# A change to a kernel

A Trainium2 kernel in raw Bass. Each change is traced through the code before it is run; then its result is given, and at the end why.

## The inputs

From the reference program:

~~~python
D_MODEL = 2048
BATCH = 1
SEQ = 256
DEPTH = 1
CHUNK = 64
Q_BLOCK = 128
FOX_HEADS = 8
FOX_HEAD_DIM = 128
DIFF_HEADS = 8
DIFF_QK_DIM = 64
DIFF_HEAD_DIM = 2 * DIFF_QK_DIM
ROPE_DIM = DIFF_QK_DIM // 4
ROPE_THETA = 500000.0
D_FF = 5504
CONV_WIDTH = 3
EPS = 1e-6
NEG_INF = -1e30
FOX_W = FOX_HEADS * FOX_HEAD_DIM
DIFF_W = DIFF_HEADS * DIFF_HEAD_DIM
MIX_W = FOX_W + DIFF_W
IN_COLS = 3 * FOX_W + FOX_HEADS + 3 * DIFF_W
kernel_name = "hybrid_fox_diffattn_convffn"
_drawn_inputs = setup_inputs
def setup_inputs(seed: int = 0) -> dict:
    key = jax.random.key(seed)
    ks = jax.random.split(key, 20)
    f32 = jnp.float32
    nrm = lambda k, shape, s: jax.random.normal(k, shape, f32) * s
    gain = lambda k, shape: 1.0 + 0.02 * jax.random.normal(k, shape, f32)
    return {
        "x": jax.random.normal(ks[0], (BATCH, SEQ, D_MODEL), f32),
        "norm1_g": gain(ks[1], (DEPTH, D_MODEL)),
        "w_in": nrm(ks[2], (DEPTH, D_MODEL, IN_COLS), D_MODEL ** -0.5),
        "b_forget": 3.0 + 0.5 * jax.random.normal(ks[3], (DEPTH, FOX_HEADS), f32),
        "fox_q_g": gain(ks[4], (DEPTH, FOX_HEAD_DIM)),
        "fox_k_g": gain(ks[5], (DEPTH, FOX_HEAD_DIM)),
        "diff_q_g": gain(ks[6], (DEPTH, DIFF_QK_DIM)),
        "diff_k_g": gain(ks[7], (DEPTH, DIFF_QK_DIM)),
        "lam_q1": nrm(ks[8], (DEPTH, DIFF_QK_DIM), 0.1),
        "lam_k1": nrm(ks[9], (DEPTH, DIFF_QK_DIM), 0.1),
        "lam_q2": nrm(ks[10], (DEPTH, DIFF_QK_DIM), 0.1),
        "lam_k2": nrm(ks[11], (DEPTH, DIFF_QK_DIM), 0.1),
        "diff_subln_g": gain(ks[12], (DEPTH, DIFF_HEAD_DIM)),
        "w_out": nrm(ks[13], (DEPTH, MIX_W, D_MODEL), MIX_W ** -0.5),
        "norm2_g": gain(ks[14], (DEPTH, D_MODEL)),
        "w_up": nrm(ks[15], (DEPTH, D_MODEL, 2 * D_FF), D_MODEL ** -0.5),
        "conv_w": nrm(ks[16], (DEPTH, CONV_WIDTH, 2 * D_FF), CONV_WIDTH ** -0.5),
        "conv_b": nrm(ks[17], (DEPTH, 2 * D_FF), 0.02),
        "w_down": nrm(ks[18], (DEPTH, D_FF, D_MODEL), D_FF ** -0.5),
    }
def setup_inputs(seed=0):
    import zlib
    import numpy as np
    out = dict(_drawn_inputs(seed))
    spreads = {}
    factors = {'norm1_g': 2.754,
     'fox_q_g': 8.0,
     'fox_k_g': 8.0,
     'diff_q_g': 4.749,
     'diff_k_g': 5.14,
     'lam_k1': 8.0,
     'lam_q2': 8.0,
     'diff_subln_g': 5.8,
     'norm2_g': 4.179,
     'conv_b': 4.385}
    for name, (base, spread) in spreads.items():
        noise = np.random.default_rng([zlib.crc32(name.encode()), seed]).standard_normal(out[name].shape)
        drawn = base * np.exp(spread * noise) if base else spread * noise
        out[name] = __import__('jax').numpy.asarray(drawn.astype(out[name].dtype))
    for name, factor in factors.items():
        out[name] = (out[name] * factor).astype(out[name].dtype)
    return out
~~~

## The kernel

This version passes the check below. Parts that the changes do not touch are left out, as marked.

~~~python
from contextlib import ExitStack
import numpy as np
import concourse.bass as bass
from concourse import mybir
F32 = mybir.dt.float32
F32R = mybir.dt.float32r
ALU = mybir.AluOpType
ACT = mybir.ActivationFunctionType
AX_X = mybir.AxisListType.X
P = 128
S, D, F = 256, 2048, 5504
H = 8
HD = 128
HEADS = 2 * H
M = S // P
KT = D // P
FT = F // P
QKV = 3 * HD
CHUNK, ROPE_HALF, DQK = 64, 8, 64
# ... lines 20 to 22 left out
RING = 4
PW = 1024
W0 = 2 * (QKV + H)
W1 = 2 * QKV
WARM_UP = 11
XW = 2 * S
IN_PIECES = 8 * HEADS
BATCH = 4
FULL = FT // BATCH
LAST = FT - FULL * BATCH
OUT_PIECES, UP_PIECES, DOWN_PIECES = KT * KT // 8, (FULL + 1) * KT, FT * KT // 8
OUT0 = IN_PIECES
UP0 = OUT0 + OUT_PIECES
UP_LAST0 = UP0 + FULL * KT
DOWN0 = UP0 + UP_PIECES
UW, LW = BATCH * P, LAST * P
UB = S + 2
# ... lines 40 to 43 left out
SROW = P + S
# ... lines 45 to 47 left out
R_DG, R_BF, R_LAM, R_FG, R_END = np.cumsum([0, 8 * 2 * ROPE_HALF // 2, M * H, 4 * DQK, 2 * HD]).tolist()
V_G1, V_G2, V_SG, V_DQ, V_DK, V_CW, V_END = np.cumsum([0, KT, KT, 1, 1, 1, 8 * FT]).tolist()
B_T, B_S, B_O = 4, 5, 7
UP_BANKS = [[2, 3, 6, 7], [0, 1, 4, 5]]
OUT_BANKS = [0, 1, 6, 3] + [4, 5, 0, 1] * 3
PAIR = [(h, b) for b in range(3) for h in (0, 1)] + [(0, 3)] + [(h, c - h) for c in range(4, 8) for h in (0, 1)] + [(1, 7)]
# ... lines 54 to 62 stand in the diff
FORGET_AT = dict(scale=0, logits=0, exp=1, log=2, turn=3)
# ... lines 64 to 69 stand in the diff
        def sem(name):
            return ctx.enter_context(nc.semaphore(name))
        ps = ctx.enter_context(nc.psum_tensor("ps", [P, 8 * 512], F32))
        raw = sb("raw", RING * PW)
        w_hi = sb("w_hi", RING * PW, F32R)
# ... lines 75 to 87 left out
        with ExitStack() as att:
            def sa(name, cols, dt=F32, parts=P):
                return sb(name, cols, dt, parts, att)
# ... lines 91 to 95 left out
            row = sa("row", R_END)
            ones_row = sa("ones_row", S, F32, H)
            warm_r = sa("warm_r", 512, F32R)
            qkv = sa("qkv", 3 * M * QKV)
            sq = sa("sq", M * 2 * HD)
            qn = sa("qn", 2 * M * 2 * HD)
            ss, ss2, rs, rsg, nt8 = [sa(n, 8) for n in ("ss", "ss2", "rs", "rsg", "nt8")]
# ... lines 103 to 113 left out
            rl = sa("rl", 4)
# ... lines 115 to 119 left out
            cT = sa("cT", S, F32, H)
            cq = sa("cq", M * H)
            sg = sa("sg", 1)
            with ExitStack() as early:
                xtok = sb("xtok", M * D, stack=early)
# ... lines 125 to 130 stand in the diff
            qkT = sa("qkT", 512)
            qnT = sa("qnT", 512)
# ... lines 133 to 140 left out
        raw_landed = [sem(f"raw_landed{s}") for s in range(RING)]
# ... lines 142 to 155 left out
        hi_ready, split_done, piece_used = sem("hi_ready"), sem("split_done"), sem("piece_used")
        evac_done, z_evac = sem("evac_done"), sem("z_evac")
# ... lines 158 to 164 stand in the diff
        pt_done, pT_ready, pv_done = sem("pt_done"), sem("pT_ready"), sem("pv_done")
        osq_done, oturn_done, ors_done, onorm_done = sem("osq_done"), sem("oturn_done"), sem("ors_done"), sem("onorm_done")
        mixhi_done, mixlo_done = sem("mixhi_done"), sem("mixlo_done")
# ... lines 168 to 179 left out
        def bank(b, lo=0, n=512):
            return ps[:, b * 512 + lo:b * 512 + lo + n]
        def f32(ap):
# ... lines 183 to 188 stand in the diff
            return slot(raw, g % RING, w)
        def first_landed(g):
            return ahead_landed[g - RING] if RING <= g < RING + AHEAD else raw_landed[g % RING]
# ... lines 192 to 209 left out
        def x1_block(o, m, blk, at=0, n=BLOCK):
# ... lines 211 to 214 left out
        def _(sp):
# ... lines 216 to 221 left out
            for g, (h, b) in enumerate(PAIR):
# ... lines 223 to 226 left out
                if g and h == 0:
                    sp.dma_start(first_raw(g, W0), w0_d[b]).then_inc(first_landed(g), 16)
                if h == 1:
                    sp.dma_start(first_raw(g, W1), win_d[b * P:(b + 1) * P, :]).then_inc(first_landed(g), 16)
            for c in range(4):
                m, k = divmod(c, 2)
                sp.dma_start(xtok[:, c * PW:(c + 1) * PW], xtok_d[m][:, k * PW:(k + 1) * PW]).then_inc(xtok_landed[c], 16)
            sp.dma_start(row[:, 0:R_FG], row_d[0:1, 0:R_FG].partition_broadcast(P)).then_inc(row_landed, 16)
            def in_pieces(i):
                for b in range(RING):
                    sp.wait_ge(split_done, i * RING + (b - RING + 1))
                    sp.dma_start(slot(raw, b, W1), win_d[bass.ds(i * (RING * P) + (b - 8) * P, P), :]
                                 ).then_inc(raw_landed[b], 16)
            sp.dma_start(const[:, 0:C_EARLY], const_d[:, 0:C_EARLY]).then_inc(const_landed, 16)
            with sp.Fori(4, 15) as i:
                in_pieces(i)
            sp.wait_ge(c_ready, 1)
            sp.dma_start(c_d, cT[:]).then_inc(c_stored, 16)
            sp.dma_start(row[:, R_FG:R_END], row_d[0:1, R_FG:R_END].partition_broadcast(P)).then_inc(fox_landed, 16)
            sp.dma_start(const[:, C_FM:C_FM + P], const_d[:, C_EARLY:C_EARLY + P]).then_inc(fox_landed, 16)
            in_pieces(15)
            in_pieces(16)
            sp.wait_ge(c_stored, 16)
# ... lines 250 to 257 stand in the diff
                    for b in range(RING):
# ... lines 259 to 265 stand in the diff
                sp.wait_ge(split_done, g - RING + 1)
                sp.dma_start(slot(raw, g % RING), wrest_d[(g - IN_PIECES) * P:(g - IN_PIECES + 1) * P, :]
                             ).then_inc(raw_landed[g % RING], 16)
            def store(count, o, m, blk, at=0, n=BLOCK):
                sp.wait_ge(o_done, count)
                c = o * PW + blk * BLOCK + at
                sp.dma_start(out_d[m * P:(m + 1) * P, c:c + n], x1_block(o, m, blk, at, n)).then_inc(stored, 16)
# ... lines 273 to 278 left out
            sp.wait_ge(stored, 16 * 9)
        @block.tensor
        def _(pe):
# ... lines 282 to 295 left out
            def transposes(f, p, kind):
                pe.wait_ge(normed if kind == "fox" else rope_done, f)
                for i in range(2 * M):
                    qk, m = i // M, i % M
                    c = (p * M + m) * 2 * HD + qk * HD
# ... lines 301 to 307 stand in the diff
                        w = (qb + 1) * P
# ... lines 309 to 314 stand in the diff
                for i in range(3):
# ... lines 316 to 322 stand in the diff
                if kind == "fox":
                    pe.matmul(bank(B_O, 0, S), v[0], pT[:, 0:S], start=True, stop=False, skip_group_check=True)
                    pe.matmul(bank(B_O, P, P), v[1], pT[:, S:SROW], start=False, stop=True,
                              skip_group_check=True).then_inc(pv_done, 1)
                    return
                pe.matmul(bank(B_O, 0, P), pT[:, 0:P], v[0], start=True, stop=True, skip_group_check=True)
                pe.matmul(bank(B_O, P, P), pT[:, P:S], v[0], start=False, stop=False, skip_group_check=True)
                pe.matmul(bank(B_O, P, P), pT[:, S:SROW], v[1], start=False, stop=True,
                          skip_group_check=True).then_inc(pv_done, 1)
# ... lines 332 to 342 left out
            def attention_steps(f, p, kind, b, at):
# ... lines 344 to 350 stand in the diff
                    values(f, p, kind)
            def projection(f, par, b):
                pe.wait_ge(split_done, f * 8 + (b + 1))
                if b == 0:
                    pe.wait_ge(evac_done, f * 4 - 4)
                for k2 in range(2):
                    last = mm3_tokens(par, QKV, 2 * b + k2, b % RING, k2)
                last.then_inc(piece_used, 1)
            def frame(f, par, kind, at=None, trail=False, late=False, forget=False, spill=False):
                for b in range(8):
# ... lines 361 to 368 stand in the diff
                        pe.wait_ge(c_ready, 1)
                    attention_steps(f, 1 - par, kind, b, at)
                    if forget and b == FORGET_AT["turn"]:
                        forget_turn()
# ... lines 373 to 376 left out
            for g, (h, b) in enumerate(PAIR):
                for k2 in range(2):
                    if g < HALVED and k2 == 0:
                        pe.wait_ge(lo_first, g + 1)
                    else:
                        pe.wait_ge(split_done, g + 1)
# ... lines 383 to 401 left out
            for b in range(8):
# ... lines 403 to 405 left out
                if b == 3:
                    out_transposes(1)
                    pe.wait_ge(pT_ready, 2)
                    transposes(3, 0, "diff")
                if b == 4:
                    values(2, 1, "diff")
                    scores(3, "diff")
                if b == 6:
                    out_transposes(2)
                if b == 7:
# ... lines 416 to 423 stand in the diff
            frame(HEADS - 1, 1, "fox", BLOCK_AT, spill=True)
            for b in range(8):
                pe.wait_ge(split_done, OUT0 + b + 1)
                for t in (0, 1, 2, 4, 5, 6, 3, 7) if b == 0 else range(8):
                    kt, n = 2 * b + t // 4, t % 4
                    if b == 0 and t == 0:
                        pe.wait_ge(evac_done, 4 * (HEADS - 1))
                    if b == 0 and t == 3:
                        pe.wait_ge(evac_done, 4 * HEADS)
                    if kt >= KT - 2 and n == 0:
                        pe.wait_ge(mixlo_done, kt + 1)
# ... lines 435 to 440 stand in the diff
            for n in range(4, KT):
                if n >= 6:
                    pe.wait_ge(x1_done, n - 5 if n < 8 else n - 3)
                for b in range(2):
                    g = 8 + 2 * (n - 4) + b
                    pe.wait_ge(split_done, OUT0 + g + 1)
# ... lines 447 to 451 left out
            def up_piece(nb, k, banks, w):
                pe.wait_ge(split_done, nb * KT + (UP0 + k + 1))
# ... lines 454 to 523 left out
        def _(act):
# ... lines 525 to 538 left out
            def evacuate(used, par, slot_, scale=True):
# ... lines 540 to 544 left out
                for m in range(M):
                    act.activation(qkv[:, (slot_ * M + m) * QKV:(slot_ * M + m + 1) * QKV], bank(2 * par + m, 0, QKV),
                                   ACT.Copy, scale=scales[m]).then_inc(evac_done, 1)
            def guess_rsqrt(y, x, x_ready, ln_done, guess, count):
                act.wait_ge(x_ready, count)
                act.activation(y, x, ACT.Ln).then_inc(ln_done, 1)
# ... lines 551 to 571 stand in the diff
                    for qb in range(2):
                        lo, n = c * SROW + qb * P, P * (1 + qb)
                        i = 2 * c + qb
                        last = act.activation(s_sb[:, lo:lo + n], s_sb[:, lo:lo + n], ACT.Exp, bias=nmx[:, i:i + 1],
# ... lines 576 to 582 stand in the diff
                    act.activation(pT[:, S:SROW], bank(B_T, S, P), ACT.Copy, scale=r1[:, 1:2]).then_inc(pT_ready, 1)
                    return
                act.activation(pT[:], bank(B_T, 0, SROW), ACT.Copy).then_inc(pT_ready, 1)
            def mix_hi(f, kind):
                act.wait_ge(pv_done if kind == "fox" else oturn_done, f)
                if kind == "fox":
                    src, scale = bank(B_O, 0, S), 1.0
                else:
                    src, scale = bank(B_O, S, S), sg[:]
                act.activation(part(tile(mixed, f - 1, 2 * S, 2 * S), 0), by_half(src), ACT.Copy,
                               scale=scale).then_inc(mixhi_done, 1)
            def out_sums(f):
                act.wait_ge(pv_done, f)
# ... lines 596 to 601 left out
            def attention_steps(f, kind, b, at):
                if b == at.get("turn"):
                    copy_qkT(f, kind)
                if b == at["scores"]:
                    exps(f, kind)
                if b == at.get("probs"):
                    copy_pT(f)
                if b == at.get("values") and kind == "fox":
                    mix_hi(f, kind)
# ... lines 611 to 628 left out
            def head_norm(f, kind):
                n = 4 if kind == "fox" else 8
# ... lines 631 to 656 stand in the diff
                        forget_steps(b)
            def first_pair(g):
                h, b = PAIR[g]
                if g < HALVED:
                    half = (W1 if h else W0) // 2
                    for k in range(2):
# ... lines 663 to 666 left out
                        else:
                            act.wait_ge(raw_landed[g], 16)
                        act.activation(slot(w_hi, g, half, k * half), slot(raw, g, half, k * half),
                                       ACT.Copy).then_inc(hi_ready if k else hi_first, 1)
# ... lines 671 to 700 left out
                    exps(2, "diff")
# ... lines 702 to 712 left out
                    exps(1, "diff")
# ... lines 714 to 718 left out
            for b in range(8):
# ... lines 720 to 732 left out
                if b == 4:
                    out_sums(2)
                    out_guess(2)
                    exps(3, "diff")
                if b == 5:
                    mix_hi(2, "diff")
# ... lines 739 to 750 stand in the diff
                act.wait_ge(x1_done, n + 1)
                act.activation(part(tile(xs, n, 2 * S, 2 * S), 0), by_half(tile(xT, n)), ACT.Copy,
                               scale=tile(vec, n, 1, 1, V_G2)).then_inc(x1hi_done, 1)
# ... lines 754 to 759 stand in the diff
            def out_split(g):
                split_hi(OUT0 + g, g % RING, OUT0 // RING + 1 + g // RING)
# ... lines 762 to 783 left out
            def move_up(pb, c, par, w):
                i, jj = divmod(c, 4)
# ... lines 786 to 791 left out
                src = utT[32 * i:32 * (i + 1), 0:2 * n * P].rearrange("p (m n j t) -> p m n j t", m=M, n=n, j=4)[:, :, :, jj]
                dst = uT[32 * jj:32 * (jj + 1), par * 2 * BATCH * UB:(par * 2 * BATCH + n) * UB].rearrange("p (n q) -> p n q", q=UB)
                dst = dst[:, :, 2:UB].rearrange("p n (m t) -> p m n t", m=M)[:, :, :, 32 * i:32 * (i + 1)]
# ... lines 795 to 880 left out
            def move_block(i, jj):
                src = x1_t[32 * i:32 * (i + 1), :].rearrange("p (n m t) -> p m n t", n=KT, m=M)[:, :, :, 32 * jj:32 * (jj + 1)]
                dst = x1_tok[32 * jj:32 * (jj + 1), :].rearrange("p (m n d) -> p m n d", n=KT, m=M)[:, :, :, 32 * i:32 * (i + 1)]
# ... lines 884 to 891 left out
        def _(dve):
# ... lines 893 to 902 left out
            def newton(out, x, y, t, guess, count, sq_done, half_done, done):
                dve.wait_ge(guess, count)
                dve.tensor_tensor(t, y, y, ALU.mult).then_inc(sq_done, 1)
                dve.wait_ge(sq_done, count)
                dve.scalar_tensor_tensor(out=t, in0=x, scalar=-0.5, in1=t, op0=ALU.mult, op1=ALU.mult).then_inc(half_done, 1)
                dve.wait_ge(half_done, count)
                dve.scalar_tensor_tensor(out=out, in0=t, scalar=1.5, in1=y, op0=ALU.add, op1=ALU.mult).then_inc(done, 1)
# ... lines 910 to 914 left out
            def norm_stats(f, kind, unscaled=False):
# ... lines 916 to 920 left out
                if unscaled:
# ... lines 922 to 924 left out
                                                 eps_q[:, m:m + 1], None, ALU.add)
# ... lines 926 to 932 stand in the diff
                newton(rs[:, 0:n], ss2[:, 0:n], rsg[:, 0:n], nt8[:, 0:n], rstd_guess, f, rstd_sq, rstd_half, rstd_done)
                dve.wait_ge(rstd_done, f)
                dve.wait_ge(evac_done, f * 4)
                if kind == "diff":
                    for m in range(M):
                        src = qkv[:, (v * M + m) * QKV:(v * M + m) * QKV + 2 * HD].rearrange("p (n w) -> p n w", w=w)
                        by = rs[:, m * 4:(m + 1) * 4].unsqueeze(2).to_broadcast([P, 4, w])
                        to = qn[:, (p * M + m) * 2 * HD:(p * M + m + 1) * 2 * HD].rearrange("p (n w) -> p n w", w=w)
                        last = dve.tensor_tensor(to, src, by, ALU.mult)
                    last.then_inc(normed, 1)
                    return
                if isinstance(f, int) and f == H + 1:
                    dve.wait_ge(fox_ready, 1)
# ... lines 946 to 960 stand in the diff
                    dve.wait_ge(head_bias, f)
                dve.wait_ge(s_done, f)
                n = 2 if kind == "fox" else 4
                for i in range(n):
                    c, lo, w = i // 2, (i % 2) * P, P * (1 + i % 2)
                    add = hbias[:, lo:lo + w] if kind == "fox" else const[:, C_DM + lo:C_DM + lo + w]
                    last = dve.tensor_tensor_reduce(out=s_sb[:, c * SROW + lo:c * SROW + lo + w], in0=bank(B_S + c, lo, w),
                                                    in1=add, scale=1.0, scalar=NEG, op0=ALU.add, op1=ALU.max,
                                                    accum_out=mx[:, i:i + 1])
# ... lines 970 to 983 stand in the diff
                dve.scalar_tensor_tensor(out=tile(le, f % 2, M, M), in0=lsum[:, 0:2], scalar=EPS, in1=lsum[:, 0:2], op0=ALU.mult,
                                         op1=ALU.mult)
                dve.wait_ge(recip_done, f)
                if first:
                    dve.wait_ge(lam_ready, 1)
                dve.scalar_tensor_tensor(out=rll[:], in0=lsum[:, 0:2], scalar=lams[:, 1:2], in1=rl[:, 2:4], op0=ALU.mult,
                                         op1=ALU.mult).then_inc(lrecip_done, 1)
                dve.wait_ge(lrecip_done, f)
                for qb in range(2):
                    lo, w = qb * P, P * (1 + qb)
                    last = dve.scalar_tensor_tensor(out=pd[:, lo:lo + w], in0=s_sb[:, SROW + lo:SROW + lo + w],
# ... lines 995 to 1000 stand in the diff
                                         op1=ALU.add).then_inc(ors_in, 1)
# ... lines 1002 to 1007 left out
            def mix_lo(f, kind):
                dve.wait_ge(mixhi_done, f)
                mxt = tile(mixed, f - 1, 2 * S, 2 * S)
                if kind == "fox":
                    dve.tensor_tensor(part(mxt, 1), by_half(bank(B_O, 0, S)), part(f32(mxt), 0),
                                      ALU.subtract).then_inc(mixlo_done, 1)
                else:
                    dve.scalar_tensor_tensor(out=part(mxt, 1), in0=by_half(bank(B_O, S, S)), scalar=sg[:],
                                             in1=part(f32(mxt), 0), op0=ALU.mult, op1=ALU.subtract).then_inc(mixlo_done, 1)
            def forget_bias(f):
                first = isinstance(f, int) and f == H + 1
# ... lines 1019 to 1021 left out
                for qb in range(2):
                    lo, w = qb * P, P * (1 + qb)
                    last = dve.scalar_tensor_tensor(out=hbias[:, lo:lo + w], in0=tile(cbc, f - (H + 1), w),
                                                    scalar=tile(cq, f - (H + 1), 1, M, qb),
                                                    in1=const[:, C_FM + lo:C_FM + lo + w], op0=ALU.subtract,
                                                    op1=ALU.add)
# ... lines 1028 to 1038 stand in the diff
                if kind == "fox" and b == 0:
                    forget_bias(f)
                if trail and b == TRAIL_AT["sums"]:
# ... lines 1042 to 1046 left out
            def parameters():
# ... lines 1048 to 1050 left out
                dve.scalar_tensor_tensor(out=qsc[:], in0=vec[:, V_DQ:V_DQ + 1], scalar=float(DQK) ** 0.5,
                                         in1=vec[:, V_DK:V_DK + 1], op0=ALU.mult, op1=ALU.mult).then_inc(gains_ready, 1)
# ... lines 1053 to 1072 left out
            def forget_logits():
                dve.wait_ge(z_evac, M)
                dve.tensor_tensor(z_part(1), z_part(0), row[:, R_BF:R_BF + M * H], ALU.add).then_inc(z_step, 1)
                dve.wait_ge(z_step, 1)
                dve.tensor_scalar(z_part(3), z_part(1), -1.0, None, ALU.mult).then_inc(z_step, 1)
# ... lines 1078 to 1087 left out
            def split_next(f, b, w=W1):
                split_lo(f * 8 + (b + 4), b % RING, w)
            def forget_steps(b):
                if b == FORGET_AT["logits"]:
# ... lines 1092 to 1109 stand in the diff
                        forget_steps(b)
            def first_pair(g):
# ... lines 1112 to 1114 left out
                if g < HALVED:
                    half = (W1 if h else W0) // 2
                    for k in range(2):
# ... lines 1118 to 1120 left out
                        dve.tensor_tensor(slot(w_lo, g, half, k * half), slot(raw, g, half, k * half),
                                          f32(slot(w_hi, g, half, k * half)),
                                          ALU.subtract).then_inc(split_done if k else lo_first, 1)
# ... lines 1124 to 1167 left out
            for b in range(8):
                if b == 4:
                    out_stats(2)
                    dve.wait_ge(p_ready, 2)
                    row_maxima(3, "diff")
                    norm_o(2)
                if b == 5:
                    dve.wait_ge(pt_done, 2)
# ... lines 1176 to 1184 left out
                    norm_o(1)
                split_next(3, b)
# ... lines 1187 to 1198 stand in the diff
                dve.tensor_tensor(u, by_parity(bank(b, S, S)), by_half(tile(xT, n)), ALU.add).then_inc(xu_done, 1)
                dve.wait_ge(xu_done, n + 1)
                dve.tensor_tensor(by_half(tile(xT, n)), by_parity(bank(b, 0, S)), u, ALU.add).then_inc(x1_done, 1)
            def x1_lo(n):
                dve.wait_ge(x1hi_done, n + 1)
                xst = tile(xs, n, 2 * S, 2 * S)
                dve.scalar_tensor_tensor(out=part(xst, 1), in0=by_half(tile(xT, n)), scalar=tile(vec, n, 1, 1, V_G2),
                                         in1=part(f32(xst), 0), op0=ALU.mult,
                                         op1=ALU.subtract).then_inc(h2_ready, 1)
            for b in range(8):
                before_split(HEADS, "fox", b, OUT_AT)
                split_lo(OUT0 + b + 4, b % RING)
                if b == 1:
                    mix_lo(HEADS - 1, "fox")
                after_split(HEADS, "fox", b, OUT_AT)
            dve.wait_ge(piece_used, OUT0 + 8)
            def out_split(g):
                split_lo(OUT0 + g, g % RING)
            def out_tile(n):
                if n >= 4:
                    dve.wait_ge(piece_used, OUT0 + 2 * n + 2)
# ... lines 1220 to 1401 left out
def lay_out(x, norm1_g, w_in, b_forget, fox_q_g, fox_k_g, diff_q_g, diff_k_g, lam_q1, lam_k1, lam_q2, lam_k2,
# ... lines 1403 to 1437 left out
    turn = 2 * ROPE_HALF
    row = np.concatenate([dq[:turn], dq[:turn], dk[:turn], dk[:turn], b_forget[0], b_forget[0],
                          lam_q1[0], lam_k1[0], lam_q2[0], lam_k2[0], fox_q_g[0], fox_k_g[0]])[None]
    def turned(g, fill):
# ... lines 1442 to 1447 left out
    return dict(xT=f(xT), xtok=f(np.asarray(x)[0].reshape(M, P, D)), w0=f(head(0)), win=f(win), wrest=f(np.concatenate([out0, out1, up, down])), const=f(const),
                row=f(row), vec=f(vec))
# ... lines 1450 to 1459 left out
~~~

## The check

Each version is built for the chip and then run in the instruction-level simulator with its race detector on. The run must end, and the outputs must be finite and agree with the reference within bounds. A version can fail by a data race, a semaphore race, a deadlock, NaN or inf, wrong values, a read of memory that it has not written, or a refusal by the build. The simulator fills memory that was never written with NaN and refuses most reads of bytes that still belong to an earlier tile.

## Change 1, to the kernel above

~~~diff
--- before.py
+++ after.py
@@ -54,9 +54,8 @@
 X_BEFORE = (2, 4, 6, 7, 9, 11, 13)
 HALVED, AHEAD = 4, 8
 PAIR_END0 = PAIR.index((0, 7)) + 1
-BLOCK_AT = dict(scores=5, probs=7)
-MOVES = {1: (0, 4), 2: (4, 9), 3: (9, 14), 4: (14, 16)}
-FOX1_AT = dict(turn=2, scores=3, probs=6, values=7)
+BLOCK_AT = dict(scores=6)
+QK0, P_STOP = H + 1, HEADS - 1
 DIFF_AT = dict(turn=2, scores=3, probs=6, values=7)
 TRAIL_AT = dict(sums=1, norm=2, turn=4, hi=5, lo=6)
 CONV_TAIL = {11 + 3 * t: (FULL - 1, t, BATCH) for t in range(BATCH)} | {28 + 3 * t: (FULL, t, LAST) for t in range(LAST)}
@@ -64,6 +63,8 @@
 OUT_AT = dict(turn=1, scores=2, probs=4, values=5)
 def hybrid_layer_kernel(nc, xT_d, xtok_d, w0_d, win_d, wrest_d, const_d, row_d, vec_d, out_d):
     c_d = nc.dram_tensor("c_scratch", (H, S), F32, kind="Internal").ap()
+    qk_d = nc.dram_tensor("qk_scratch", (P, 2 * S), F32, kind="Internal").ap()
+    p_d = nc.dram_tensor("p_scratch", (P, SROW), F32, kind="Internal").ap()
     with ExitStack() as ctx:
         def sb(name, cols, dt=F32, parts=P, stack=ctx):
             return stack.enter_context(nc.sbuf_tensor(name, [parts, cols], dt))
@@ -125,6 +126,7 @@
             cbc = sa("cbc", H * S)
             s_sb = sa("s_sb", 2 * SROW)
             pd = sa("pd", SROW)
+            pdT = sa("pdT", SROW)
             pT = sa("pT", SROW)
             osq = sa("osq", S)
             on = sa("on", S)
@@ -158,7 +160,8 @@
         sumsq_done, rstd_half, rstd_done, normed = sem("sumsq_done"), sem("rstd_half"), sem("rstd_done"), sem("normed")
         gains_ready, gained = sem("gains_ready"), sem("gained")
         rope_prod, rope_done, trig_ready = sem("rope_prod"), sem("rope_done"), sem("trig_ready")
-        qk_turned = sem("qk_turned")
+        qk_turned, qk_stored, qk_landed = sem("qk_turned"), sem("qk_stored"), sem("qk_landed")
+        p_turned, p_stored, pT_landed = sem("p_turned"), sem("p_stored"), sem("pT_landed")
         tp_done, qkT_ready, s_done = sem("tp_done"), sem("qkT_ready"), sem("s_done")
         rowmax_done, negmax_done, exp_done = sem("rowmax_done"), sem("negmax_done"), sem("exp_done")
         recip_done, lrecip_done, map2_done, p_ready = sem("recip_done"), sem("lrecip_done"), sem("map2_done"), sem("p_ready")
@@ -183,6 +186,10 @@
             return ap.bitcast(F32)
         def slot(t, s, n=PW, at=0):
             return t[:, s * PW + at:s * PW + at + n]
+        def blocks_counted(f):
+            return f - (QK0 - 1)
+        def pe_turned(f):
+            return f - max(0, min(f, P_STOP - 1) - (QK0 - 1))
         def first_raw(g, w):
             if RING <= g < RING + AHEAD:
                 return raw_ahead[:, (g - RING) * W0:(g - RING) * W0 + w]
@@ -250,8 +257,52 @@
             sp.dma_start(cbc[:], c_d.rearrange("h s -> (h s)").partition_broadcast(P)).then_inc(cbc_landed, 16)
             sp.dma_start(cq[:], c_d.rearrange("h (m p) -> p (h m)", p=P), allow_slow_non_contiguous=True
                          ).then_inc(cq_landed, 16)
-            with sp.Fori(17, IN_PIECES // RING) as i:
+            with sp.Fori(17, 2 * QK0 + 1) as i:
                 in_pieces(i)
+            def one_piece(g):
+                sp.wait_ge(split_done, g - RING + 1)
+                if g < IN_PIECES:
+                    sp.dma_start(slot(raw, g % RING, W1), win_d[(g - 8) * P:(g - 7) * P, :]).then_inc(raw_landed[g % RING], 16)
+                else:
+                    sp.dma_start(slot(raw, g % RING), wrest_d[(g - IN_PIECES) * P:(g - IN_PIECES + 1) * P, :]
+                                 ).then_inc(raw_landed[g % RING], 16)
+            def store_p(f):
+                sp.wait_ge(p_turned, blocks_counted(f))
+                if f > QK0:
+                    sp.wait_ge(pT_landed, 64 * blocks_counted(f - 1))
+                sp.dma_start(p_d, pdT[:]).then_inc(p_stored, 16)
+            def load_pT(f):
+                sp.wait_ge(p_stored, 16 * blocks_counted(f))
+                sp.wait_ge(pv_done, f - 1)
+                for j in range(4):
+                    src = p_d[:, j * 3 * 32:(j + 1) * 3 * 32].rearrange("(i r) c -> r i c", i=4)
+                    sp.dma_start(pT[32 * j:32 * (j + 1), :].rearrange("r (i c) -> r i c", i=4), src).then_inc(pT_landed, 16)
+            def store_qk(f):
+                sp.wait_ge(qk_turned, blocks_counted(f))
+                if f > QK0:
+                    sp.wait_ge(qk_landed, 64 * blocks_counted(f - 1))
+                sp.dma_start(qk_d, qnT[:]).then_inc(qk_stored, 16)
+            def load_qkT(f):
+                sp.wait_ge(qk_stored, 16 * blocks_counted(f))
+                sp.wait_ge(s_done, f - 1)
+                for j in range(4):
+                    src = qk_d[:, j * 4 * 32:(j + 1) * 4 * 32].rearrange("(i r) c -> r i c", i=4)
+                    sp.dma_start(qkT[32 * j:32 * (j + 1), :].rearrange("r (i c) -> r i c", i=4), src).then_inc(qk_landed, 16)
+            one_piece(8 * QK0 + 4)
+            one_piece(8 * QK0 + 5)
+            for f in range(QK0, HEADS):
+                one_piece(8 * f + 6)
+                if f > QK0:
+                    store_p(f - 1)
+                    load_pT(f - 1)
+                store_qk(f)
+                one_piece(8 * f + 7)
+                one_piece(8 * f + 8)
+                load_qkT(f)
+                for g in range(8 * f + 9, 8 * f + 14):
+                    one_piece(g)
+            one_piece(OUT0 + 6)
+            one_piece(OUT0 + 7)
             sp.dma_start(vec[:, V_CW:V_END], vec_d[:, V_CW:V_END]).then_inc(conv_landed, 16)
             def rest_pieces(first, stop, w):
                 with sp.Fori(first // RING, stop // RING) as i:
@@ -259,7 +310,7 @@
                         sp.wait_ge(split_done, i * RING + (b - RING + 1))
                         sp.dma_start(slot(raw, b, w), wrest_d[bass.ds(i * (RING * P) + (b - IN_PIECES) * P, P), 0:w]
                                      ).then_inc(raw_landed[b], 16)
-            rest_pieces(IN_PIECES, UP_LAST0, PW)
+            rest_pieces(OUT0 + 8, UP_LAST0, PW)
             rest_pieces(UP_LAST0, DOWN0, 2 * LW)
             rest_pieces(DOWN0, ALL_PIECES, PW)
             for g in range(ALL_PIECES // RING * RING, ALL_PIECES):
@@ -301,7 +352,7 @@
                     last = pe.transpose(bank(B_T, i * P, P), qn[:, c:c + HD], ident)
                 last.then_inc(tp_done, 1)
             def scores(f, kind):
-                pe.wait_ge(qkT_ready, f)
+                pe.wait_ge(qkT_ready, H + 1 if isinstance(f, int) and f == HEADS else f)
                 rows = [slice(0, P)] if kind == "fox" else [slice(c * DQK, (c + 1) * DQK) for c in range(2)]
                 for qb in range(M):
                     for c, r in enumerate(rows):
@@ -309,6 +360,21 @@
                         last = pe.matmul(bank(B_S + c, qb * P, w), qkT[r, qb * P:(qb + 1) * P], qkT[r, S:S + w], start=True,
                                          stop=True, skip_group_check=True)
                 last.then_inc(s_done, 1)
+            def block_scores(f):
+                pe.wait_ge(qk_landed, f * 64 - 64 * (QK0 - 1))
+                turned = qkT[:].rearrange("p (u m n) -> p n m u", m=M, n=2)
+                for qb in range(M):
+                    last = pe.matmul(bank(B_S, qb * P, (qb + 1) * P), turned[:, 0, qb], turned[:, 1, 0:qb + 1], start=True,
+                                     stop=True, skip_group_check=True)
+                last.then_inc(s_done, 1)
+            def block_values(f, p):
+                pe.wait_ge(pT_landed, f * 64 - 64 * (QK0 - 1))
+                pe.wait_ge(mixlo_done, f - 1)
+                v = [qkv[:, (p * M + m) * QKV + 2 * HD:(p * M + m + 1) * QKV] for m in range(M)]
+                turned = pT[:].rearrange("p (i s t) -> p s i t", i=4, s=3)
+                pe.matmul(bank(B_O, 0, S), v[0], turned[:, 0:2], start=True, stop=False, skip_group_check=True)
+                pe.matmul(bank(B_O, P, P), v[1], turned[:, 2], start=False, stop=True,
+                          skip_group_check=True).then_inc(pv_done, 1)
             def prob_transposes(f, kind):
                 pe.wait_ge(p_ready, f)
                 src = s_sb if kind == "fox" else pd
@@ -316,7 +382,7 @@
                     last = pe.transpose(bank(B_T, i * P, P), src[:, i * P:(i + 1) * P], ident)
                 last.then_inc(pt_done, 1)
             def values(f, p, kind, first=False):
-                pe.wait_ge(pT_ready, f)
+                pe.wait_ge(pT_ready, pe_turned(f))
                 if not first:
                     pe.wait_ge(mixlo_done, f - 1)
                 v = [qkv[:, (p * M + m) * QKV + 2 * HD:(p * M + m + 1) * QKV] for m in range(M)]
@@ -344,7 +410,10 @@
                 if b == at.get("turn"):
                     transposes(f, p, kind)
                 if b == at["scores"]:
-                    scores(f, kind)
+                    if at is BLOCK_AT:
+                        block_scores(f)
+                    else:
+                        scores(f, kind)
                 if b == at.get("probs"):
                     prob_transposes(f, kind)
                 if b == at.get("values"):
@@ -361,8 +430,8 @@
                     projection(f, par, b)
                     if late and b == 1:
                         values(f - 1, par, "diff")
-                    if spill and b == 1:
-                        values(f - 1, par, "fox")
+                    if spill and b == 4:
+                        block_values(f - 1, par)
                     if trail and b == TRAIL_AT["turn"]:
                         out_transposes(f - 1)
                     if forget and b == at["probs"]:
@@ -416,8 +485,8 @@
                     prob_transposes(3, "diff")
             for f in range(4, H + 1):
                 frame(f, f % 2, "diff", DIFF_AT, trail=True, late=f == 4, forget=f == 5)
-            frame(H + 1, 1, "fox", FOX1_AT, trail=True)
-            frame(H + 2, 0, "fox", BLOCK_AT)
+            frame(H + 1, 1, "fox", BLOCK_AT, trail=True)
+            frame(H + 2, 0, "fox", BLOCK_AT, spill=True)
             with pe.Fori(H // 2 + 1, H - 1) as i:
                 frame(i * 2 + 1, 1, "fox", BLOCK_AT, spill=True)
                 frame(i * 2 + 2, 0, "fox", BLOCK_AT, spill=True)
@@ -435,6 +504,8 @@
                     mxt = mixed[:, kt * 2 * S:(kt + 1) * 2 * S]
                     last = mm3_features(OUT_BANKS[n], b % RING, t, mxt, kt == 0, kt == KT - 1)
                 last.then_inc(piece_used, 1)
+                if b == 0:
+                    prob_transposes(HEADS - 1, "fox")
                 if b == 1:
                     values(HEADS - 1, 0, "fox")
                 attention_steps(HEADS, 1, "fox", b, OUT_AT)
@@ -551,21 +622,12 @@
                 act.wait_ge(ln_done, count)
                 act.activation(y, y, ACT.Exp, scale=-0.5).then_inc(guess, 1)
             def copy_qkT(f, kind):
-                act.wait_ge(tp_done, H + 2 if isinstance(f, int) and f == HEADS else f)
+                act.wait_ge(tp_done, H + 1 if isinstance(f, int) and f == HEADS else f)
                 if kind == "fox":
                     act.activation(qkT[:], bank(B_T), ACT.Copy).then_inc(qkT_ready, 1)
                     return
                 act.activation(qkT[:, 0:S], bank(B_T, 0, S), ACT.Copy, scale=qsc[:])
                 act.activation(qkT[:, S:2 * S], bank(B_T, S, S), ACT.Copy).then_inc(qkT_ready, 1)
-            def move_qk(f, c):
-                i, jj = divmod(c, 4)
-                if c == 0:
-                    act.wait_ge(qk_turned, f - (H + 1))
-                src = qnT[32 * i:32 * (i + 1), :].rearrange("p (m n j t) -> p m n j t", m=M, n=2, j=4)[:, :, :, jj]
-                dst = qkT[32 * jj:32 * (jj + 1), :].rearrange("p (n m t) -> p m n t", n=2, m=M)[:, :, :, 32 * i:32 * (i + 1)]
-                last = act.activation(dst, src, ACT.Copy)
-                if c == 15:
-                    last.then_inc(qkT_ready, 1)
             def exps(f, kind):
                 act.wait_ge(negmax_done, f)
                 for c in range(1 if kind == "fox" else 2):
@@ -576,7 +638,7 @@
                                               accum_out=lsum[:, i:i + 1])
                 last.then_inc(exp_done, 1)
             def copy_pT(f, unscaled=False):
-                act.wait_ge(pt_done, f)
+                act.wait_ge(pt_done, pe_turned(f))
                 if unscaled:
                     act.wait_ge(r1_ready, 1)
                     act.activation(pT[:, 0:S], bank(B_T, 0, S), ACT.Copy, scale=r1[:, 0:1])
@@ -631,26 +693,15 @@
                 guess_rsqrt(rsg[:, 0:n], ss2[:, 0:n], rstd_in, rstd_ln, rstd_guess, f)
             def split_next(f, b, w=W1):
                 split_hi(f * 8 + (b + 4), b % RING, f * 2 + (2 + b // 4), w)
-            def frame(f, par, kind, next_kind, at=None, trail=False, last=False, forget=False, blocks=False, spill=False):
+            def frame(f, par, kind, next_kind, at=None, trail=False, last=False, forget=False, spill=False):
                 for b in range(8):
                     if b == 7:
                         evacuate(f * 8 + 8, par, par)
-                        if blocks:
-                            copy_pT(f)
-                        if next_kind == "diff":
-                            head_norm(f + 1, next_kind)
+                        head_norm(f + 1, next_kind)
                     split_next(f, b, PW if last and b >= 4 else W1)
-                    if b == 7 and next_kind == "fox":
-                        head_norm(f + 1, next_kind)
-                    if spill and b == 1:
+                    if spill and b == 4:
                         mix_hi(f - 1, "fox")
-                    if blocks:
-                        for c in range(*MOVES.get(b, (0, 0))):
-                            move_qk(f, c)
-                        if b == at["scores"]:
-                            exps(f, kind)
-                    else:
-                        attention_steps(f, kind, b, at)
+                    attention_steps(f, kind, b, at)
                     if trail:
                         trailing_steps(f, b)
                     if forget:
@@ -739,12 +790,12 @@
             act.wait_ge(z_raw, 1)
             for f in range(4, H + 1):
                 frame(f, f % 2, "diff", "diff" if f < H else "fox", DIFF_AT, trail=True, forget=f == 5)
-            frame(H + 1, 1, "fox", "fox", FOX1_AT, trail=True)
-            frame(H + 2, 0, "fox", "fox", BLOCK_AT, blocks=True)
+            frame(H + 1, 1, "fox", "fox", BLOCK_AT, trail=True)
+            frame(H + 2, 0, "fox", "fox", BLOCK_AT, spill=True)
             with act.Fori(H // 2 + 1, H - 1) as i:
-                frame(i * 2 + 1, 1, "fox", "fox", BLOCK_AT, blocks=True, spill=True)
-                frame(i * 2 + 2, 0, "fox", "fox", BLOCK_AT, blocks=True, spill=True)
-            frame(HEADS - 1, 1, "fox", "fox", BLOCK_AT, last=True, blocks=True, spill=True)
+                frame(i * 2 + 1, 1, "fox", "fox", BLOCK_AT, spill=True)
+                frame(i * 2 + 2, 0, "fox", "fox", BLOCK_AT, spill=True)
+            frame(HEADS - 1, 1, "fox", "fox", BLOCK_AT, last=True, spill=True)
             def x1_parts(n, par, first=False):
                 if not first:
                     act.wait_ge(x1sum_done, n - 1)
@@ -754,6 +805,8 @@
                 act.activation(sqt[:, par * S:(par + 1) * S], tile(xT, n), ACT.Square).then_inc(x1sq_done, 1)
             for b in range(8):
                 split_hi(OUT0 + b + 4, b % RING, OUT0 // RING + 2 + b // 4)
+                if b == 0:
+                    copy_pT(HEADS - 1)
                 if b == 1:
                     mix_hi(HEADS - 1, "fox")
                 attention_steps(HEADS, "fox", b, OUT_AT)
@@ -926,7 +979,7 @@
                     last.then_inc(rstd_in, 1)
                 else:
                     dve.tensor_scalar(ss2[:, 0:n], ss[:, 0:n], float(w * EPS), None, ALU.add).then_inc(rstd_in, 1)
-            def norm_apply(f, p, kind, v=None):
+            def norm_apply(f, p, kind, v=None, blocks=False):
                 n = 4 if kind == "fox" else 8
                 w = 2 * M * HD // n
                 v = p if v is None else v
@@ -946,15 +999,22 @@
                 for m in range(M):
                     for j in range(2):
                         src = qkv[:, (p * M + m) * QKV + j * w:(p * M + m) * QKV + (j + 1) * w]
+                        gain = row[:, R_FG + j * w:R_FG + (j + 1) * w]
                         i = m * 2 + j
-                        last = dve.scalar_tensor_tensor(
-                            out=qn[:, (p * 2 * M + i) * w:(p * 2 * M + i + 1) * w], in0=src, scalar=rs[:, i:i + 1],
-                            in1=row[:, R_FG + j * w:R_FG + (j + 1) * w], op0=ALU.mult, op1=ALU.mult)
+                        to = qn[:, (p * 2 * M + i) * w:(p * 2 * M + i + 1) * w]
+                        if blocks:
+                            src, gain = [a.rearrange("p (j t) -> p j t", j=4) for a in (src, gain)]
+                            to = qn[:, p * 2 * M * w:(p + 1) * 2 * M * w].rearrange("p (j n t) -> p n j t", j=4, n=2 * M)[:, i]
+                        last = dve.scalar_tensor_tensor(out=to, in0=src, scalar=rs[:, i:i + 1], in1=gain, op0=ALU.mult,
+                                                        op1=ALU.mult)
                 last.then_inc(normed, 1)
             def turn_qk(f, p):
                 dve.wait_ge(normed, f)
-                dve.wait_ge(qkT_ready, f - 1)
-                dve.transpose(qnT[:], qn[:, p * 2 * M * HD:(p + 1) * 2 * M * HD]).then_inc(qk_turned, 1)
+                if not (isinstance(f, int) and f == QK0):
+                    dve.wait_ge(qk_stored, f * 16 - 16 * QK0)
+                turned = qnT[:].rearrange("p (j t c) -> p j c t", j=4, c=2 * M)
+                dve.transpose(turned, qn[:, p * 2 * M * HD:(p + 1) * 2 * M * HD].rearrange("p (j c t) -> p j c t", j=4, c=2 * M)
+                              ).then_inc(qk_turned, 1)
             def row_maxima(f, kind):
                 dve.wait_ge(chunk_ready, 1)
                 if kind == "fox":
@@ -970,14 +1030,18 @@
                 last.then_inc(rowmax_done, 1)
                 dve.wait_ge(rowmax_done, f)
                 dve.tensor_scalar(nmx[:, 0:n], mx[:, 0:n], -1.0, None, ALU.mult).then_inc(negmax_done, 1)
-            def normalise(f, kind, first=False):
+            def normalise(f, kind, first=False, blocks=False):
                 dve.wait_ge(exp_done, f)
                 if kind == "fox":
                     dve.reciprocal(rl[:, 0:2], lsum[:, 0:2]).then_inc(recip_done, 1)
                     dve.wait_ge(recip_done, f)
                     for qb in range(2):
                         lo, w = qb * P, P * (1 + qb)
-                        last = dve.tensor_scalar(s_sb[:, lo:lo + w], s_sb[:, lo:lo + w], rl[:, qb:qb + 1], None, ALU.mult)
+                        src = to = s_sb[:, lo:lo + w]
+                        if blocks:
+                            src = src.rearrange("p (s j t) -> p s j t", j=4, t=32)
+                            to = pd[:].rearrange("p (j s t) -> p s j t", j=4, s=3)[:, qb:2 * qb + 1]
+                        last = dve.tensor_scalar(to, src, rl[:, qb:qb + 1], None, ALU.mult)
                     last.then_inc(p_ready, 1)
                     return
                 dve.reciprocal(rl[:, 2:4], lsum[:, 2:4]).then_inc(recip_done, 1)
@@ -995,6 +1059,11 @@
                                                     scalar=rll[:, qb:qb + 1], in1=s_sb[:, lo:lo + w], op0=ALU.mult,
                                                     op1=ALU.add)
                 last.then_inc(p_ready, 1)
+            def turn_p(f):
+                dve.wait_ge(p_ready, f)
+                if not (isinstance(f, int) and f == QK0):
+                    dve.wait_ge(p_stored, f * 16 - 16 * QK0)
+                dve.transpose(pdT[:], pd[:]).then_inc(p_turned, 1)
             def out_stats(f):
                 dve.wait_ge(osq_done, f)
                 dve.scalar_tensor_tensor(out=oms[:], in0=oss[:], scalar=1.0 / HD, in1=tile(le, f % 2, M, M), op0=ALU.mult,
@@ -1028,11 +1097,11 @@
                 last.then_inc(head_bias, H + 1 if first else 1)
             def z_part(i):
                 return z[:, i * M * H:(i + 1) * M * H]
-            def before_split(f, kind, b, at, trail=False):
+            def before_split(f, kind, b, at, trail=False, p_blocks=False):
                 if b == at["scores"]:
                     row_maxima(f, kind)
                 if b == at["scores"] + 1:
-                    normalise(f, kind)
+                    normalise(f, kind, blocks=p_blocks)
                 if trail and b == TRAIL_AT["lo"]:
                     mix_lo(f - 1, "diff")
             def after_split(f, kind, b, at, trail=False):
@@ -1092,18 +1161,21 @@
                     forget_logits()
                 if b == FORGET_AT["turn"]:
                     forget_sums()
-            def frame(f, p, kind, next_kind, at=None, trail=False, last=False, forget=False, turn=False, spill=False):
+            def frame(f, p, kind, next_kind, at=None, trail=False, last=False, forget=False, turn=False, spill=False,
+                      p_blocks=False):
                 for b in range(8):
-                    before_split(f, kind, b, at, trail)
+                    before_split(f, kind, b, at, trail, p_blocks)
                     if b == 7:
                         norm_stats(f + 1, next_kind)
-                        norm_apply(f + 1, 1 - p, next_kind)
+                        if p_blocks:
+                            turn_p(f)
+                        norm_apply(f + 1, 1 - p, next_kind, blocks=turn)
                         if turn:
                             turn_qk(f + 1, 1 - p)
                     if forget and b == FORGET_AT["log"]:
                         forget_log()
                     split_next(f, b, PW if last and b >= 4 else W1)
-                    if spill and b == 1:
+                    if spill and b == 4:
                         mix_lo(f - 1, "fox")
                     after_split(f, kind, b, at, trail)
                     if forget:
@@ -1187,12 +1259,13 @@
                 if b == 2:
                     mix_lo(1, "diff")
             for f in range(4, H + 1):
-                frame(f, 1 - f % 2, "diff", "diff" if f < H else "fox", DIFF_AT, trail=True, forget=f == 5)
-            frame(H + 1, 0, "fox", "fox", FOX1_AT, trail=True, turn=True)
-            frame(H + 2, 1, "fox", "fox", BLOCK_AT, turn=True)
+                frame(f, 1 - f % 2, "diff", "diff" if f < H else "fox", DIFF_AT, trail=True, forget=f == 5,
+                      turn=f == H)
+            frame(H + 1, 0, "fox", "fox", BLOCK_AT, trail=True, turn=True, p_blocks=True)
+            frame(H + 2, 1, "fox", "fox", BLOCK_AT, turn=True, spill=True, p_blocks=True)
             with dve.Fori(H // 2 + 1, H - 1) as i:
-                frame(i * 2 + 1, 0, "fox", "fox", BLOCK_AT, turn=True, spill=True)
-                frame(i * 2 + 2, 1, "fox", "fox", BLOCK_AT, turn=True, spill=True)
+                frame(i * 2 + 1, 0, "fox", "fox", BLOCK_AT, turn=True, spill=True, p_blocks=True)
+                frame(i * 2 + 2, 1, "fox", "fox", BLOCK_AT, turn=True, spill=True, p_blocks=True)
             frame(HEADS - 1, 0, "fox", "fox", BLOCK_AT, last=True, spill=True)
             def x1_tile(n, b, par):
                 u = by_half(xu[:, par * S:(par + 1) * S])
~~~

### Trace

1. The diff, hunk by hunk.
- Tables: `BLOCK_AT` is `scores=6` only; `MOVES` and `FOX1_AT` go; `QK0` = 9, `P_STOP` = 15.
- DRAM scratch `qk_d` [128,512] and `p_d` [128,384]; SBUF `pdT` (1536 bytes per partition); six semaphores.
- SP: `Fori(17, 19)`, then `one_piece`, `store_p`, `load_pT`, `store_qk`, `load_qkT`; `rest_pieces` starts at piece 136.
- PE: `block_scores` (bank 5), `block_values` (bank 7) at b=4 of the next frame; `prob_transposes(15)` moves into the output phase; `pe_turned` counts.
- ACT: `move_qk` removed; `tp_done` wait 9; `head_norm` now always before the b=7 split; `copy_pT(15)` in output b=0.
- DVE: block layouts in `norm_apply`, `normalise`; strided `turn_qk`; new `turn_p`; `mix_lo` at b=4.

2. Piece coverage. `Fori(17, 19)` loads 68..75. Two `one_piece` calls load 76 and 77. Trip f=9 loads 78, 79, 80, then 81..85; f=10 starts at 86; f=15 ends with 129..133. Then 134 and 135, and the loop resumes at 136//4 = 34. Every piece appears once and in order, so the per-slot `raw_landed` counts hold. The wait `g - RING + 1` equals the old `i * RING + (b - RING + 1)`. Pieces from 128 take full-width `wrest_d` rows, which matches `PW if last and b >= 4`.

3. Are the q/k bytes in the right places? `norm_apply` puts column 32j+t of item c = 2m+n (n: q or k) at j·128 + c·32 + t. `turn_qk` transposes 32×32 blocks in the order (j, c) and writes each at j·128 + t·4 + c. So `qnT[32i+r, j·128+4t+c]` holds token 32i+t, feature 32j+r. `load_qkT` for j copies rows (i r) to `qkT[32j+r, i·128 + 4t + c]`, that is column 4u+c with u = 32i+t. `"p (u m n) -> p n m u"` reads exactly u·4 + 2m + n. For qb=1 the moving operand is two runs of 128 tokens, m first, filling 256 columns of bank 5 in the old key order. Correct.

4. The probabilities. `normalise` writes slab s, key 32j+t, to `pd` at j·96+s·32+t; qb=0 gives slab 0 and qb=1 gives slabs 1 and 2, so all 384 columns are written. `turn_p` leaves `pdT[32i+r, j·96+s·32+t]` = slab s, query 32i+t, key 32j+r. `load_pT` places it at `pT[32j+r, i·96+s·32+t]`, and `"p (i s t) -> p s i t"` yields keys on partitions, queries in order. `turned[:, 0:2]` meets `v[0]` for both query blocks, `turned[:, 2]` meets `v[1]` for query block 1. This is the arithmetic of the fox branch of `values`.

5. Operand forms. The `turn_qk` output is [128,4,4,32] with steps 128, 1, 4; the input has the same shape. Both are a partition dim and three free dims, with dim 0 stepping one partition. The Trainium skill says VectorE transposes independent 32×32 blocks, and each innermost run of 32 is one block row. It does not give an access-pattern limit for the transpose. The moving operand [128,2,4,32] also has three free dims, against a flat 256-column output; counts agree. The stationary q has element step 4. The loads have partition dim 32 first on SBUF and 96- or 128-element contiguous rows, so the DMA partition-step warning does not apply.

6. Semaphore values. `blocks_counted(9)` = 1, (14) = 6, (15) = 7. Each load group adds 4×16 = 64. `block_scores(9)` waits 64, (15) waits 448. Could a later group fill an earlier count? `store_qk(f)` waits `64 * blocks_counted(f - 1)` before the next group exists; `store_p` does the same. No partial counts mix. `turn_qk(10)` waits `qk_stored` 16, `turn_p(14)` waits `p_stored` 80: the previous store each time.

7. Counters that now skip heads. `tp_done`: 8 differential heads, then head count 16 makes 9, matching `H + 1`; `qkT_ready` likewise. `pe_turned(15)` = 15−6 = 9 and `pe_turned(16)` = 10; `pt_done` and `pT_ready` reach 9 from f=15 and 10 from f=16. `p_turned` is produced for f=9..14, and `store_p(f - 1)` runs for f=10..15. They agree. Frame 15 has `turn` and `p_blocks` false, so `qn` for head 16 and `s_sb` for head 15 keep the plain layout that the PE transposes read.

8. Overwrites. `qkT` is rewritten after `sp.wait_ge(s_done, f - 1)`; `pT` after `pv_done, f - 1`, including the hand-over from f=8. `copy_pT(15)` follows `pt_done` 9, issued on PE after `block_values(14)`; the Trainium skill says matmuls complete in program order. `normalise(9)` writes `pd`, last read by `prob_transposes(8)`; `exp_done` 9 descends from `s_done` 9, later on PE. `qnT` and `pdT` are rewritten after their store semaphores. The scratch DRAM is rewritten after the load counts and read after the store counts.

9. Same-engine reads on VectorE. The skill warns that program order does not make these safe. `turn_p` begins `dve.wait_ge(p_ready, f)` and `turn_qk` begins `dve.wait_ge(normed, f)`. Covered.

10. PSUM and V. Bank 7: `block_values(f-1)` waits `mixlo_done, f - 1` in its own index, so frame 10 waits 8, reached by the trailing `mix_lo(8)` at b=6 of frame 9. Bank 5: `block_scores(f+1)` follows `qk_turned`, issued after `row_maxima(f)` had its `rowmax_done` awaited. V of head count 9 lies in slot 0; frame 10 evacuates into slot 0 at b=7 only after `piece_used` 88, later on PE than `block_values(9, 0)` at b=4. Bank 4 in the output phase: `values(15)` waits `pT_ready` before `transposes(16)`, and `scores(16)` waits `qkT_ready` before `prob_transposes(16)`.

11. Can SP block its own feed? Frame 9: SP loads 78 after piece 74 is split (frame 8, b=6), waits `qk_turned` 1 from frame 8 b=7, stores, loads 79 after the b=7 split and 80 after piece 76 (frame 9 b=0), then issues `load_qkT(9)`. PE reaches `block_scores(9)` at b=6 needing pieces up to 78; nothing before it needs that load. Middle trip f=12: `store_p(11)` needs `turn_p(11)` at frame 11 b=7, and `load_pT(11)` needs `pv_done` 10 from frame 11 b=4. Frame 12 b=3 then needs piece 103, loaded after both. DVE has passed those turns, so no cycle. At f=15 the same holds; output b=0 waits `p_ready` 15 from frame 15 b=7.

12. ACT and DVE at b=7: DVE `normalise` waits on `exps` issued at ACT b=6; DVE then needs ACT's statistics, and `head_norm` now comes before the split. PE's b=7 piece was split at b=3. No cycle shows. `mix_hi` and `mix_lo` both stand after the b=4 splits, and `block_values` needs only pieces already split.

13. Space. `pdT` adds 1.5 KiB; the total cannot be formed. `cbc`, `s_sb` and their neighbours follow the closed `early` scope, so `pdT` may lie over `xtok`; it is first written in frame 9. The last DMA read of `pdT` is ordered before PE through `p_stored` and `pT_landed`, so later reuse after the scope is ordered.

14. Weighing. No certain fault stands. The riskiest access is the rewrite of `pT` by DMA beside the earlier values matmuls, closed by `sp.wait_ge(pv_done, f - 1)`. The residual doubt is whether the strided transpose and the multi-dim moving operands are accepted, and the unprinted lines. The forecast is a pass.

Verdict before the run: it passes the check (chance of passing: 80 in 100).

### Result

The version passed the check. It also gave the right result on a Trainium2 chip.

## Why change 1 passed

A near version failed with a data race:

~~~text
PsumBankConflict: PSUM bank conflict (core 0): Activation READ(ps) and the earlier PE WRITE(ps) both use PSUM bank 4, partitions 0-31, and nothing orders them: the earlier instruction is PE instruction #1742 and engine Activation is only synchronized with PE instructions through #1723.
Prior Instruction I-2456 :  PE Matmult out=[dt.float32@ps_set+2304:[[4096, 128], [1, 128]]] in=[dt.float32@const_set+64:[[960, 128], [1, 128]], dt.float32@s_sb_set+256:[[768, 128], [1, 128]]] start_tensor_calc=True stop_tensor_calc=True is_transpose=True tile_size=(128, 128) tile_position=(0, 0)  update:S[pt_done]++1
[cut]
~~~

From that version to this one:

~~~diff
--- before.py
+++ after.py
@@ -61,5 +61,5 @@
 CONV_TAIL = {11 + 3 * t: (FULL - 1, t, BATCH) for t in range(BATCH)} | {28 + 3 * t: (FULL, t, LAST) for t in range(LAST)}
 FORGET_AT = dict(scale=0, logits=0, exp=1, log=2, turn=3)
-OUT_AT = dict(turn=0, scores=2, probs=4, values=5)
+OUT_AT = dict(turn=1, scores=2, probs=4, values=5)
 def hybrid_layer_kernel(nc, xT_d, xtok_d, w0_d, win_d, wrest_d, const_d, row_d, vec_d, out_d):
     c_d = nc.dram_tensor("c_scratch", (H, S), F32, kind="Internal").ap()
@@ -505,7 +505,7 @@
                     last = mm3_features(OUT_BANKS[n], b % RING, t, mxt, kt == 0, kt == KT - 1)
                 last.then_inc(piece_used, 1)
+                if b == 0:
+                    prob_transposes(HEADS - 1, "fox")
                 if b == 1:
-                    prob_transposes(HEADS - 1, "fox")
-                if b == 2:
                     values(HEADS - 1, 0, "fox")
                 attention_steps(HEADS, 1, "fox", b, OUT_AT)
@@ -806,7 +806,7 @@
             for b in range(8):
                 split_hi(OUT0 + b + 4, b % RING, OUT0 // RING + 2 + b // 4)
+                if b == 0:
+                    copy_pT(HEADS - 1)
                 if b == 1:
-                    copy_pT(HEADS - 1)
-                if b == 2:
                     mix_hi(HEADS - 1, "fox")
                 attention_steps(HEADS, "fox", b, OUT_AT)
@@ -1282,5 +1282,5 @@
                 before_split(HEADS, "fox", b, OUT_AT)
                 split_lo(OUT0 + b + 4, b % RING)
-                if b == 2:
+                if b == 1:
                     mix_lo(HEADS - 1, "fox")
                 after_split(HEADS, "fox", b, OUT_AT)
~~~

The most fragile place is bank 4 at the start of the output phase, used by both turns: P for head 15 and q/k for head 16. PE runs `prob_transposes(HEADS - 1, "fox")` at b=0. At b=1, `values(HEADS - 1, 0, "fox")` waits `pe.wait_ge(pT_ready, pe_turned(f))`, value 9, before `transposes` of head 16 rewrites the bank under `OUT_AT = dict(turn=1, ...)`. ACT's `copy_pT` has finished by then. Later `scores` waits `qkT_ready` 9 before the next P turn.

The near version had `turn=0` and the P turn at b=1. PE turned q/k, then P, and `prob_transposes` waits only `p_ready`, so nothing made PE wait for `copy_qkT`. The message's write starts at `ps_set+2304`, which is 2048+256: the third block of bank 4, from `s_sb`, incrementing `pt_done`. The Activation read is likely `copy_qkT`: `copy_pT` waits for that `pt_done`, and ACT is synchronized only through #1723, short of #1742.

The rule is in the message and in the Trainium skill on PSUM bank collisions: two engines on one bank and quadrant must be ordered. The near version on a chip: not run.

The trace in hindsight. The forecast was right. Step 10 decided it: "`values(15)` waits `pT_ready` before `transposes(16)`" is the order the near version lacked. Step 7's counts recompute: `pe_turned(15)` = 9, `pe_turned(16)` = 10, `tp_done` 9.

Step 1 is false in "six semaphores": five are new (`qk_stored`, `qk_landed`, `p_turned`, `p_stored`, `pT_landed`), while `qk_turned` already existed.

Step 13 rested on left-out lines for space; the `early` scope that closes before `pdT` is printed, but the addresses that would put `pdT` over `xtok` are not shown. Step 14 named the `pT` rewrite as riskiest; the message points to bank 4. The result settles its doubt: the strided transpose and the multi-dim moving operands were accepted, and gave the right result on the chip.

To carry over. When a change reorders two transposes that share a PSUM bank, check that the writing engine itself waits for the other engine's copy out of the first before it issues the second.
